# A change to a kernel

A Trainium2 kernel in Tile for eight cores. Each change is traced through the code before it is run; then its result is given, and at the end why.

## The inputs

From the reference program:

~~~python
D_MODEL = 1024
BATCH = 1
SEQ = 128
DEPTH = 1
DEC_BATCH = 1
DEC_SEQ = 1024
PAST_LEN = 128
GRID_W = 64
N_FOURIER_GROUPS = 4
FOURIER_GROUP = D_MODEL // 8
D_FOURIER = N_FOURIER_GROUPS * FOURIER_GROUP
N_HEADS = 8
QK_NOPE = D_MODEL // 16
QK_ROPE = D_MODEL // 32
V_DIM = D_MODEL // 16
Q_RANK = D_MODEL // 4
KV_RANK = D_MODEL // 8
D_ATTN = N_HEADS * V_DIM
ROPE_THETA = 10000.0
EPS = 1e-6
Q_BLOCK = 128
SPLITS = (D_FOURIER, D_FOURIER, Q_RANK, KV_RANK, QK_ROPE, D_ATTN, D_MODEL, D_MODEL)
D_IN = 2 * D_FOURIER + Q_RANK + KV_RANK + QK_ROPE + D_ATTN + 2 * D_MODEL
kernel_name = 'fnet_mla_gated_hybrid_dit_step'
_drawn_inputs = setup_float32
def setup_float32(seed: int = 0) -> dict:
    key = jax.random.key(0)
    ks = jax.random.split(key, 20)
    f32 = jnp.float32
    def nrm(k, shape, scale=1.0):
        return jax.random.normal(k, shape, dtype=f32) * scale
    return {
        'x_prompt': nrm(ks[0], (BATCH, SEQ, D_MODEL)),
        'x_sample': nrm(ks[1], (DEC_BATCH, DEC_SEQ, D_MODEL)),
        'cache_ckv': nrm(ks[2], (DEC_BATCH, DEPTH, PAST_LEN, KV_RANK)),
        'cache_krope': nrm(ks[3], (DEC_BATCH, DEPTH, PAST_LEN, QK_ROPE)),
        'c': nrm(ks[4], (DEC_BATCH, D_MODEL)),
        'c_ctx': nrm(ks[5], (D_MODEL,)),
        'w_ada': nrm(ks[6], (DEPTH, D_MODEL, 3 * D_MODEL), 0.5 * D_MODEL ** -0.5),
        'b_ada': nrm(ks[7], (DEPTH, 3 * D_MODEL), 0.02),
        'w_in': nrm(ks[8], (DEPTH, D_MODEL, D_IN), D_MODEL ** -0.5),
        'q_norm_g': 1.0 + nrm(ks[9], (DEPTH, Q_RANK), 0.02),
        'w_uq': nrm(ks[10], (DEPTH, Q_RANK, N_HEADS * (QK_NOPE + QK_ROPE)), Q_RANK ** -0.5),
        'kv_norm_g': 1.0 + nrm(ks[11], (DEPTH, KV_RANK), 0.02),
        'w_ukv': nrm(ks[12], (DEPTH, KV_RANK, N_HEADS * (QK_NOPE + V_DIM)), KV_RANK ** -0.5),
        'w_f_out': nrm(ks[13], (DEPTH, D_FOURIER, D_MODEL), D_FOURIER ** -0.5),
        'w_a_out': nrm(ks[14], (DEPTH, D_ATTN, D_MODEL), D_ATTN ** -0.5),
        'w_out': nrm(ks[15], (DEPTH, D_MODEL, D_MODEL), D_MODEL ** -0.5),
        'final_norm_g': 1.0 + nrm(ks[16], (D_MODEL,), 0.02),
    }
def setup_float32(seed=0):
    import zlib
    import numpy as np
    out = dict(_drawn_inputs(seed))
    spreads = {}
    factors = {'cache_ckv': 8.0,
     'cache_krope': 8.0,
     'q_norm_g': 8.0,
     'w_uq': 3.951,
     'final_norm_g': 2.857}
    for name, (base, spread) in spreads.items():
        noise = np.random.default_rng([zlib.crc32(name.encode()), seed]).standard_normal(out[name].shape)
        drawn = base * np.exp(spread * noise) if base else spread * noise
        out[name] = __import__('jax').numpy.asarray(drawn.astype(out[name].dtype))
    for name, factor in factors.items():
        out[name] = (out[name] * factor).astype(out[name].dtype)
    return out
def setup_inputs():
    return {k: jnp.asarray(v).astype(jnp.bfloat16) for k, v in setup_float32(0).items()}
~~~

## The kernel

This version passes the check below. Parts that the changes do not touch are left out, as marked.

~~~python
import numpy as np
import concourse.bass as bass
import concourse.tile as tile
from concourse import mybir
from concourse.libnrt import PhysicalAddress
from concourse.kernels.custom_comms.operand import get_peer_info
ALLC = ("core_a", "core_b", "hbm")
G = [list(range(8))]
F32 = mybir.dt.float32
F16 = mybir.dt.float16
BF = mybir.dt.bfloat16
AF = mybir.ActivationFunctionType
ALU = mybir.AluOpType
EPS = 1e-6
QSCALE = 96.0 ** -0.5
def input_shard_spec():
    return {
        "x_prompt": (None, ALLC, None),
        "x_sample": (None, ALLC, None),
        "w_ada": (None, None, ALLC),
        "b_ada": (None, ALLC),
        "w_ukv": (None, None, ("core_a", "core_b")),
    }
def _tables():
    f16 = np.float16
    ident = np.eye(128)
    a = np.arange(128)
    ang = 2 * np.pi * np.outer(a, a) / 128
    blk = np.kron(np.eye(16), np.ones((8, 8)))
    til = np.zeros((128, 128))
    til[0:8] = np.kron(np.ones((1, 16)), np.eye(8))
    for (d, c0, g) in ((0, 8, -1.0), (8, 0, 1.0), (16, 24, -1.0), (24, 16, 1.0)):
        for i in range(8):
            til[96 + c0 + i, d + i] = g
    cst = np.concatenate([ident, np.cos(ang), np.sin(ang), blk, til], 1).astype(f16)
# ... lines 36 to 51 left out
    seq = np.zeros((2, 128, 2, 4, 512), f16)
    pr = np.zeros((2, 128, 2, 64), f16)
# ... lines 54 to 69 left out
def _chip(arm):
    base = arm.logical - arm.logical % 8
    cores = [PhysicalAddress(arm.pa.node_id, arm.pa.rid, pnc) for pnc in range(8)]
    return arm.logical % 8, {q.to_logical() - base: q for q in cores}
def kernel(tc, ins, outs):
# ... lines 75 to 79 left out
    V, A, P, T = nc.vector, nc.scalar, nc.gpsimd, nc.tensor
    from contextlib import ExitStack
    with ExitStack() as st:
        sb = st.enter_context(tc.sbuf_pool(name="sb", bufs=1))
        wk = st.enter_context(tc.sbuf_pool(name="wk", bufs=2))
        pmm = st.enter_context(tc.psum_pool(name="pmm", bufs=2))
        psm = st.enter_context(tc.psum_pool(name="psm", bufs=3))
        pst = st.enter_context(tc.psum_pool(name="pst", bufs=2))
        po = st.enter_context(tc.psum_pool(name="po", bufs=1))
        st.enter_context(tc.manual_schedule())
        def mm(dt=F32, n=512):
            return pmm.tile([128, n], dt, name="mm", tag="mm")
        def m2(dt=F32, n=512):
            return psm.tile([128, n], dt, name="m2", tag="ps")
        def pi(ap):
            return ap.rearrange("q (p i) -> q p i", p=2)
        def ip(ap):
            return ap.rearrange("q (i p) -> q p i", p=2)
        modA = sb.tile([128, 8, 6], F32, name="modA")
        ckvA = sb.tile([128, 8, 144], F16, name="ckvA")
        K = [sb.tile([128, 8, 144], F16, name=f"K{a}") for a in range(2)]
        Kc = [sb.tile([128, 128], F16, name=f"Kc{a}") for a in range(2)]
        Qs = sb.tile([128, 2, 8, 64], F16, name="Qs")
        Qp = sb.tile([128, 2, 8, 8], F16, name="Qp")
        uR = sb.tile([128, 8, 144], BF, name="uR")
        XR = sb.tile([128, 8, 144], BF, name="XR")
        H = sb.tile([128, 2, 8, 160], F16, name="H")
        Mr = sb.tile([128, 8, 144], BF, name="Mr")
        yA = [sb.tile([128, 8, 512], BF, name=f"yA{h}") for h in range(2)]
        yP = sb.tile([128, 8, 128], BF, name="yP")
        hT = H[:, 0]
        cc = st.enter_context(tc.collective(replica_groups=G, shared_outs=[modA[:], ckvA[:], K[0][0:96], K[1][0:96], Qs[0:96], Qp[0:96], uR[:], XR[:], H[:, 1], Mr[:], yA[0][:], yA[1][:], yP[:]], sems=14))
        S = list(cc.sems)
        def gather(out, in_, pat, a2a=False):
            s = S.pop(0)
            inc = cc.remote_dma_broadcast_einops(out, in_, remote_sem=s, **({"rearrange": pat} if a2a else {"repeat": pat}))
            cc.wait_inc(s, inc, acquire=[out])
        def to_peer(out, in_):
            s = S.pop(0)
            for arm in tc.SwitchCoreId([mybir.EngineType.Pool], n=128):
                r, chip = _chip(arm)
                i = get_peer_info(arm.pa, chip[r ^ 1])
                cc.remote_dma(out, in_, remote_sem=s, pid=i.peer_pid, routing_id=i.peer_routing_id, dma_engine_mask=i.peer_dma_mask)
                cc.wait_inc(s, bin(i.peer_dma_mask).count("1"), acquire=[out])
        def to_root(pairs):
            ss_ = [S.pop(0) for _ in pairs]
            for arm in tc.SwitchCoreId([mybir.EngineType.Pool], n=128):
                r, chip = _chip(arm)
                i = get_peer_info(arm.pa, chip[0])
                tot = sum(bin(get_peer_info(q, chip[0]).peer_dma_mask).count("1") for q in chip.values())
                for s, (out, in_) in zip(ss_, pairs):
                    cc.remote_dma(out[:, r, :], in_, remote_sem=s, pid=i.peer_pid, routing_id=i.peer_routing_id, dma_engine_mask=i.peer_dma_mask)
                    if r == 0:
                        cc.wait_inc(s, tot, acquire=[out])
        hist = []
        def sync_dep(a, b):
            tc.add_manual_dep(a.ins, b.ins.name, mybir.DependencyInfo(mybir.DependencyClass.Sync, mybir.DependencyReason.DATA), reason="pace")
        def load(out, in_, lag=2, after=None):
            d = nc.sync.dma_start(out=out, in_=in_)
            if lag and len(hist) >= lag:
                sync_dep(d, hist[-lag])
            if after is not None:
                sync_dep(d, after)
            hist.append(d)
        winv = ins["w_in"][0].rearrange("(k p) n -> p k n", p=128)
        def wtile(name, n, tag=None):
            return sb.tile([128, 8, n], BF, name=name, tag=tag or name)
        def load_w(t, c0, c1, lag=2, after=None):
            for h in range(2):
                load(t[:, 4 * h:4 * h + 4, :], winv[:, 4 * h:4 * h + 4, c0:c1], lag, after)
        xt = sb.tile([128, 1024], BF, name="xt")
        xp = sb.tile([128, 128], BF, name="xp")
        cs = sb.tile([128, 2, 8], BF, name="cs")
        wada = sb.tile([128, 8, 384], BF, name="wada")
        bada = sb.tile([128, 3], BF, name="bada")
        cst = sb.tile([128, 640], F16, name="cst")
        nc.sync.dma_start(out=cs[:, 0, :], in_=ins["c"][0].rearrange("(p k) -> p k", k=8))
        nc.scalar.dma_start(out=cs[:, 1, :], in_=ins["c_ctx"].rearrange("(p k) -> p k", k=8))
        A.preload_act_table_set("natural_log_exp_and_others")
        wadav = ins["w_ada"][0].rearrange("(p k) n -> p k n", k=8)
        nc.sync.dma_start(out=wada[:, 0:4, :], in_=wadav[:, 0:4, :])
        nc.sync.dma_start(out=xt[:], in_=ins["x_sample"][0])
        nc.sync.dma_start(out=wada[:, 4:8, :], in_=wadav[:, 4:8, :])
        nc.sync.dma_start(out=bada[:], in_=ins["b_ada"][0].rearrange("(i m) -> m i", i=3))
        nc.sync.dma_start(out=cst[:], in_=cst_d[:, :])
        nc.sync.dma_start(out=xp[:], in_=ins["x_prompt"][0].rearrange("t (k d) -> (t k) d", k=8))
        ident, dftc = cst[:, 0:128], cst[:, 128:384]
        wlr = wtile("wlr", 416)
        load(wlr[:, 0:4, :], winv[:, 0:4, 1024:1440], 0)
        pid = nc.sync.partition_id()
        par = nc.sync.snap(pid % 2)
        onc = sb.tile([128, 2, 128], BF, name="onc")
        wrm = sb.tile([128, 512], BF, name="wrm")
        epsT = sb.tile([128, 1], F32, name="epsT")
        half = sb.tile([128, 1], F32, name="half")
        ss = sb.tile([128, 2], F32, name="ss")
        nm = sb.tile([128, 2, 5], F16, name="nm")
        Vt = sb.tile([128, 10, 2, 65], BF, name="Vt")
# ... lines 178 to 180 left out
        def warm(n):
            pw_ = po.tile([128, 512], F32, name="pwarm", tag="pr")
            for _ in range(n):
                T.matmul(pw_[:], wrm[:, 0:128], wrm[:], start=True, stop=True)
        warm(10)
        ex = sb.tile([128, 2, 8], F32, name="ex")
# ... lines 187 to 189 left out
        sc16 = sb.tile([128, 8, 2], F16, name="sc16")
# ... lines 191 to 197 left out
        def rows(t, v):
            ap = t[96:97] if v else t[96:128]
            if len(ap.shape) > 2:
                ap = ap.rearrange("p r c -> p (r c)") if len(ap.shape) == 3 else ap.rearrange("p a r c -> p (a r c)")
            P.memset(ap.bitcast(F32), one2 if v else 0.0)
        for t in (Qs, Qp, K[0], Kc[0], K[1], Kc[1]):
            rows(t, 0)
        for t in (K[0], Kc[0], K[1], Kc[1]):
            rows(t, 1)
        junk = sb.tile([128, 1024], BF, name="junk")
        rs = sb.tile([128, 2], F32, name="rs")
        A.activation(junk[:], xt[:], AF.Square, accum_out=ss[:, 0:1])
        A.activation(rs[:, 0:1], ss[:, 0:1], AF.Ln, scale=1.0 / 1024, bias=epsT[:])
        A.activation(rs[:, 0:1], rs[:, 0:1], AF.Exp, scale=-0.5)
        A.activation(junk[:, 0:128], xp[:], AF.Square, accum_out=ss[:, 1:2])
        pa = mm()
        for i in range(3):
            for k in range(8):
                T.matmul(pa[:, 2 * i:2 * i + 2], wada[:, k, i * 128:(i + 1) * 128], sc16[:, k, :], start=(k == 0), stop=(k == 7))
        xh = sb.tile([128, 1024], F16, name="xh")
        xhp = sb.tile([128, 128], F16, name="xhp")
        for h in range(2):
            V.tensor_scalar(xh[:, 512 * h:512 * h + 512], xt[:, 512 * h:512 * h + 512], rs[:, 0:1], None, ALU.mult)
        mods = sb.tile([128, 3, 2], F32, name="mods")
        madd = V.tensor_tensor(mods[:], pa[:, 0:6].rearrange("p (i c) -> p i c", c=2), bada[:].unsqueeze(2).broadcast_to([128, 3, 2]), ALU.add)
        gather(modA[:], mods[:].rearrange("p i c -> p (i c)"), "R p f -> S p R f")
        blk = sb.tile([128, 128], F32, name="blk")
        V.tensor_copy(blk[:], cst[:, 384:512])
        rs_t = sb.tile([128, 145], F32, name="rs_t")
# ... lines 227 to 229 left out
        wuq = sb.tile([128, 2, 8, 96], BF, name="wuq")
        load(wuq[:], ins["w_uq"][0].rearrange("(k p) (h e) -> p k h e", p=128, h=8), 0)
        kg = sb.tile([128, 3], BF, name="kg")
        nc.sync.dma_start(out=kg[:, 0:1], in_=ins["kv_norm_g"][0].rearrange("(k p) -> p k", p=128))
        nc.sync.dma_start(out=kg[:, 1:3], in_=ins["q_norm_g"][0].rearrange("(k p) -> p k", p=128))
        cch = sb.tile([128, 160], BF, name="cch")
        nc.sync.dma_start(out=cch[:, 0:128], in_=ins["cache_ckv"][0, 0])
        nc.sync.dma_start(out=cch[:, 128:160], in_=ins["cache_krope"][0, 0])
        wukv = sb.tile([128, 2, 128], BF, name="wukv")
# ... lines 239 to 242 left out
        wg = [wtile(f"wg{i}", 512) for i in range(2)]
        def load_c(t, c0, step, lag=2):
            off = nc.sync.snap(par * step + c0)
            for h in range(2):
                load(t[:, 4 * h:4 * h + 4, :], winv[:, 4 * h:4 * h + 4, bass.ds(off, 512)], lag)
        load_c(wz, 512, 928)
        tab = sb.tile([128, 4224], F16, name="tab")
        tabv = tab_d[bass.ds(par, 1)].rearrange("a p c -> (a p) c")
        for (c0, c1) in ((0, 2176), (2176, 4224)):
            load(tab[:, c0:c1], tabv[:, c0:c1])
        prt = tab[:, 0:128].rearrange("p (a b) -> p a b", a=2)
        seq = tab[:, 128:4224].rearrange("p (a b c) -> p a b c", a=2, b=4)
        load_c(wg[0], 1952, 1024)
        load_c(wg[1], 2464, 1024, 3)
        wfa = sb.tile([128, 4, 1024], BF, name="wfa")
        def load_fa(name):
            nc.sync.dma_start(out=wfa[:], in_=ins[name][0].rearrange("(k p) n -> p k n", p=128))
        with tc.If(par == 0) as cmp:
            load_fa("w_f_out")
        with cmp.Else():
            load_fa("w_a_out")
        gB = sb.tile([128, 1024], BF, name="gB")
        load(gB[:], ins["final_norm_g"][:].unsqueeze(0).broadcast_to([128, 1024]))
        gP = sb.tile([128, 128], BF, name="gP")
        g8 = sb.tile([8, 128], BF, name="g8")
        load(g8[:], ins["final_norm_g"].rearrange("(k d) -> k d", k=8))
        wo = sb.tile([128, 8, 1024], BF, name="wo")
        wov = ins["w_out"][0].rearrange("(k p) n -> p k n", p=128)
        for h in range(4):
            load(wo[:, 2 * h:2 * h + 2, :], wov[:, 2 * h:2 * h + 2, :], 3)
# ... lines 273 to 280 left out
        pss = pst.tile([128, 512], F32, name="pss", tag="s2")
        T.matmul(pss[:, 0:1], blk[:], ss[:, 1:2], start=True, stop=True)
        A.activation(rs[:, 1:2], pss[:, 0:1], AF.Ln, scale=1.0 / 1024, bias=epsT[:])
        A.activation(rs[:, 1:2], rs[:, 1:2], AF.Exp, scale=-0.5)
        V.tensor_scalar(xhp[:], xp[:], rs[:, 1:2], None, ALU.mult)
        ptp = pst.tile([128, 1024], F16, name="ptp", tag="s2")
        T.transpose(ptp[:, 0:128], xhp[:], ident)
        warm(3)
        mv = modA[:].rearrange("p r (i c) -> p (r i) c", c=2)
        sc1 = sb.tile([128, 8, 2], F32, name="sc1")
        V.tensor_scalar(sc1[:], mv[:, 8:16, :], 1.0, None, ALU.add)
        tpm = sb.tile([128, 8, 16], F32, name="tpm")
        V.tensor_tensor(tpm[:], ptp[:, 0:128].rearrange("q (t k) -> q k t", k=8), sc1[:, :, 1:2].broadcast_to([128, 8, 16]), ALU.mult)
        for kk in range(8):
            pv = pts[kk % 2][:, kk // 2]
# ... lines 296 to 303 left out
        wr = sb.tile([128, 2, 8, 128], BF, name="wr")
        for (d, s, g) in ((96, 72, -1.0), (104, 64, 1.0), (112, 88, -1.0), (120, 80, 1.0)):
            P.tensor_scalar(wr[:, :, :, d:d + 8], wuq[:, :, :, s:s + 8], g, None, ALU.mult)
        kgf = sb.tile([128, 3], F32, name="kgf")
        wkv = sb.tile([128, 2, 2, 64], BF, name="wkv")
        wk_ap = wkv[:, 0].rearrange("c a e -> c (a e)")
        wv_ap = wkv[:, 1].rearrange("c a e -> c (a e)")
        c16 = sb.tile([128, 160], F16, name="c16")
        cT = sb.tile([128, 128], F16, name="cT")
        pl = m2()
# ... lines 314 to 319 left out
        sq = sb.tile([128, 432], BF, name="sq")
        A.activation(sq[:], pl[:, 0:432], AF.Square)
        krs = sb.tile([32, 144], F16, name="krs")
        kr0 = sb.tile([128, 144], F16, name="kr0")
        kt1 = sb.tile([32, 144], F32, name="kt1")
        kt2 = sb.tile([32, 144], F32, name="kt2")
# ... lines 326 to 328 left out
        uS = sb.tile([128, 4, 2, 144], BF, name="uS")
        def u_part(h):
            pu = mm()
            for t in range(2):
                g = 2 * h + t
                for k in range(8):
                    T.matmul(pu[:, t * 144:(t + 1) * 144], wu[:, k, g * 128:(g + 1) * 128], hT[:, k, 0:144], start=(k == 0), stop=(k == 7))
            return pu
        def u_evac(h, pu):
            A.copy(uS[:, 2 * h:2 * h + 2, 0, :], pu[:, 0:288].rearrange("p (a c) -> p a c", a=2))
            P.tensor_copy(uS[:, 2 * h:2 * h + 2, 1, :], uS[:, 2 * h:2 * h + 2, 0, :])
        pn = pst.tile([128, 512], F32, name="pn", tag="s2")
        warm(1)
        pr_ = pst.tile([128, 512], F32, name="pr_", tag="s2")
# ... lines 343 to 346 left out
        rl = sb.tile([128, 288], F32, name="rl")
        A.activation(rl[:], pn[:, 0:288], AF.Ln, bias=epsT[:])
        A.activation(rl[:], rl[:], AF.Exp, scale=-0.5)
        V.tensor_tensor(kt1[:], pk[96:128, 0:144], rope[0:32, :], ALU.mult)
        V.tensor_tensor(kt2[:], pr_[0:32, 0:144], rope[32:64, :], ALU.mult)
        V.tensor_tensor(krs[:], kt1[:], kt2[:], ALU.add)
        warm(2)
        ckvn = sb.tile([128, 144], F16, name="ckvn")
        cqn = sb.tile([128, 2, 144], F16, name="cqn")
        V.scalar_tensor_tensor(ckvn[:], pl[:, 0:144], kgf[:, 0:1], rl[:, 0:144], ALU.mult, ALU.mult)
        for t in range(2):
            V.scalar_tensor_tensor(cqn[:, t, :], pl[:, 144 * (t + 1):144 * (t + 2)], kgf[:, t + 1:t + 2], rl[:, 144:288], ALU.mult, ALU.mult)
        gather(ckvA[:], ckvn[:], "R q c -> S q R c")
        gather(K[0][64:96], krs[:], "R q c -> S q R c")
# ... lines 361 to 363 left out
        qs = sb.tile([96, 8, 2, 64], F16, name="qs")
        qsp = sb.tile([96, 8, 2, 8], F16, name="qsp")
        def sp(ap):
            return ap[:, :, 0:128].rearrange("q a (p i) -> q a p i", p=2)
        def prm(ap):
            return ap[:, :, 128:144].rearrange("q a (p i) -> q a p i", p=2)
        pqs = []
        for j in range(4):
            pq = mm() if j == 0 else (pst.tile([128, 512], F32, name="pq", tag="s2") if j < 3 else m2())
# ... lines 373 to 376 left out
        qts = [sb.tile([128, 2, 144], F16, name=f"qt{j}") for j in range(4)]
        qt2 = [sb.tile([96, 2, 144], F16, name=f"qu{j}") for j in range(4)]
        def q_mult(j):
            V.tensor_tensor(qts[j][64:128], pqs[j][64:128], rope[64:128, :].unsqueeze(1).broadcast_to([64, 2, 144]), ALU.mult)
        def q_rest(j):
            qo = qs[:, 2 * j:2 * j + 2].rearrange("q p a i -> q a p i")
            qpo = qsp[:, 2 * j:2 * j + 2].rearrange("q p a i -> q a p i")
            A.activation(qo[0:64], sp(pqs[j][0:64]), AF.Copy, scale=QSCALE)
            A.activation(qpo[0:64], prm(pqs[j][0:64]), AF.Copy, scale=QSCALE)
            V.tensor_copy(qt2[j][64:96], qts[j][96:128])
            P.tensor_tensor(qo[64:96], sp(qts[j][64:96]), sp(qt2[j][64:96]), ALU.add)
            P.tensor_tensor(qpo[64:96], prm(qts[j][64:96]), prm(qt2[j][64:96]), ALU.add)
        q_mult(0)
        for j in range(4):
# ... lines 391 to 395 left out
        pc = pst.tile([128, 256], F16, name="pc", tag="s2")
# ... lines 397 to 413 left out
        cp = sb.tile([128, 8, 8, 2], F16, name="cp")
        kp = [sb.tile([128, 8, 8, 2], F16, name=f"kp{a}") for a in range(2)]
# ... lines 416 to 423 left out
        for n in range(0, 10, 4):
            pvv = m2()
            m = min(4, 10 - n)
            for t in range(m):
                T.matmul(pvv[:, t * 128:(t + 1) * 128], vs[n + t], wv_ap, start=True, stop=True)
            (V.tensor_copy if n == 4 else A.copy)(Vt[:, n:n + m, :, 0:64], pvv[:, 0:m * 128].rearrange("p (t a e) -> p t a e", t=m, a=2))
        A.preload_act_table_set("exp_and_others")
        gateE = sb.tile([128, 8, 144], F32, name="gateE")
        P.tensor_scalar(gateE[:, :, 0:128], mv[:, 16:24, 0:1].broadcast_to([128, 8, 128]), 0.5, None, ALU.mult)
        P.tensor_scalar(gateE[:, :, 128:144], mv[:, 16:24, 1:2].broadcast_to([128, 8, 16]), 0.5, None, ALU.mult)
        sz = sb.tile([128, 4, 2, 144], BF, name="sz")
        tg = sb.tile([128, 8, 2, 144], F16, name="tg")
        hx = [H[:, :, k, 0:144] for k in range(8)]
        def fillers():
            for g in range(4):
# ... lines 439 to 441 left out
                tz = wk.tile([128, 288], F32, name="tz")
                A.activation(tz[:], pz[:, 0:288], AF.Tanh, scale=0.5)
                zc = wk.tile([128, 288], BF, name="zc")
# ... lines 445 to 454 left out
        fl = fillers()
        def fill(n=1):
            for _ in range(n):
                next(fl, None)
        fill(2)
        Xs = sb.tile([128, 8, 144], BF, name="Xs")
        Xv = Xs[:].rearrange("c (i b) (o t) -> c i b o t", b=2, o=2)
        on = sb.tile([128, 4, 2, 64], F16, name="on")
        onp = sb.tile([64, 2, 64], F16, name="onp")
        QA = [Qs[:, a].rearrange("q r i -> q (r i)") for a in range(2)]
        QP = [Qp[:, a].rearrange("q r i -> q (r i)") for a in range(2)]
        mxs = sb.tile([128, 2, 4, 3], F32, name="mxs")
        KP = [kp[a][:].rearrange("c r i p -> c (r i p)") for a in range(2)]
        UN = [(a, f) for a in range(2) for f in range(2)]
        AX = mybir.AxisListType.X
        def max_step(u, s):
            a, f = UN[u]
            ps = m2()
            if s == 0:
                for t in range(2):
                    q0 = (2 * f + t) * 128
                    T.matmul(ps[:, t * 128:(t + 1) * 128], QA[a][:, q0:q0 + 128], Kc[a][:], start=True, stop=True)
                if f == 0:
                    T.matmul(ps[0:64, 256:384], QP[a][:], KP[a], start=True, stop=True)
                V.tensor_reduce(mxs[:, a, 2 * f:2 * f + 2, 2:3], ps[:, 0:256].rearrange("p (t k) -> p t k", t=2), AX, ALU.max)
                if f == 0:
                    V.tensor_reduce(nm[0:64, a, 4:5], ps[0:64, 256:384], AX, ALU.max, negate=True)
            else:
                t, n = 2 * f + (s - 1) // 2, (s - 1) % 2
                T.matmul(ps[:], QA[a][:, t * 128:(t + 1) * 128], K[a][:, 4 * n:4 * n + 4, 0:128], start=True, stop=True)
                V.tensor_reduce(mxs[:, a, t, n:n + 1], ps[:], AX, ALU.max)
                if s == 4:
                    V.tensor_reduce(nm[:, a, 2 * f:2 * f + 2], mxs[:, a, 2 * f:2 * f + 2, :], AX, ALU.max, negate=True)
        def row(u):
            a, f = UN[u]
            prow = m2(F16, 384)
            for t in range(2):
                T.transpose(prow[0:1, t * 128:(t + 1) * 128], nm[:, a, 2 * f + t:2 * f + t + 1], ident)
            if f == 0:
                T.transpose(prow[0:1, 256:384], nm[:, a, 4:5], ident)
            A.copy(QA[a][96:97, 256 * f:256 * f + 256], prow[0:1, 0:256])
            if f == 0:
                A.copy(QP[a][96:97], prow[0:1, 256:320])
        pov = [None, None]
        pes = {}
        def s_step(u, s):
            a, f = UN[u]
            if f == 0 and s == 0:
                pov[a] = po.tile([128, 5, 65], F32, name="pov", tag="pr")
            pe = wk.tile([128, 512], BF, name="pe", bufs=4)
            s2 = pst.tile([128, 512], F32, name="s2", tag="s2")
# ... lines 506 to 517 left out
        def p_v(u, s):
            a, f = UN[u]
            pe = pes.pop((u, s))
            for j in range(2 if s < 4 else 1):
                kt = 2 * s + j
                for t in range(2):
                    T.matmul(pov[a][:, 2 * f + t, :], pe[:, 256 * j + t * 128:256 * j + (t + 1) * 128], Vt[:, kt, a, :], start=(u % 2 == 0 and kt == 0 and t == 0), stop=(kt == 8), skip_group_check=True)
            if s == 4 and f == 0:
                T.matmul(pov[a][0:64, 4, :], pe[:, 256:320], Vt[:, 9, a, :], start=False, stop=True, skip_group_check=True)
        def norm_o(a):
            rc = wk.tile([128, 5], F32, name="rc")
            p_ = pov[a]
            V.reciprocal(rc[:, 0:4].unsqueeze(2), p_[:, 0:4, 64:65])
            V.reciprocal(rc[0:64, 4:5], p_[0:64, 4, 64:65])
            V.scalar_tensor_tensor(on[:, :, a, :], p_[:, 0:4, 0:64], 0.5, rc[:, 0:4].unsqueeze(2).broadcast_to([128, 4, 64]), ALU.mult, ALU.mult)
            V.tensor_scalar(onp[:, a, :], p_[0:64, 4, 0:64], rc[0:64, 4:5], 0.5, ALU.mult, ALU.mult)
        uc = sb.tile([128, 4, 128], F16, name="uc")
        up = sb.tile([128, 8, 8, 2], F16, name="up")
# ... lines 536 to 538 left out
        ud = sb.tile([128, 5, 256], F16, name="ud")
        def dft_c(n, m):
            pd = mm()
            for t in range(m):
                l = uc[:, n + t] if n + t < 4 else up[:].rearrange("c r i p -> c (r i p)")
                T.matmul(pd[:, t * 256:(t + 1) * 256], l, dftc, start=True, stop=True)
            V.tensor_copy(ud[:, n:n + m, :], pd[:, 0:m * 256].rearrange("p (t f) -> p t f", t=m))
        steps = [(u, s) for u in range(4) for s in range(5)]
        EX, LAG, PV = {}, 7, 2
        for i in range(20 + LAG + PV):
# ... lines 549 to 552 left out
            else:
                fill()
            if 1 <= i < 6 and i % 2:
                fill()
            if i - 6 in (0, 5, 10, 15):
                row((i - 6) // 5)
# ... lines 559 to 565 left out
        pf = m2()
        for cs2 in range(2):
            for r in range(4):
                T.matmul(pf[:], ud[:, r, cs2 * 128:(cs2 + 1) * 128], seq[:, cs2, r, :], start=(cs2 == 0 and r == 0), stop=(cs2 == 1 and r == 3))
        A.activation(Xv[:, :, 0, :, 0:64], pf[:].rearrange("c (i o t) -> c i o t", i=4, o=2), AF.Copy, scale=0.5 / float(np.sqrt(1024 * 128.0)))
        pfp = m2()
        for cs2 in range(2):
            T.matmul(pfp[:, 0:64], ud[:, 4, cs2 * 128:(cs2 + 1) * 128], prt[:, cs2, :], start=(cs2 == 0), stop=(cs2 == 1))
        A.activation(Xv[:, :, 0, :, 64:72], pfp[:, 0:64].rearrange("c (i o t) -> c i o t", i=4, o=2), AF.Copy, scale=0.5 / 128.0)
        pA = m2(F16, 576)
        for t in range(4):
            T.transpose(pA[:, t * 128:(t + 1) * 128], on[:, t].rearrange("q a e -> q (a e)"), ident)
        T.transpose(pA[:, 512:576], onp[:].rearrange("q a e -> q (a e)"), ident[0:64, 0:64])
        pAs = pA[:, 0:512].rearrange("c (i o t) -> c i o t", i=4, o=2)
        pAp = pA[:, 512:576].rearrange("c (i o t) -> c i o t", i=4, o=2)
        for o in range(2):
            V.tensor_copy(Xv[:, :, 1, o, 0:64], pAs[:, :, 1 - o, :])
            V.tensor_copy(Xv[:, :, 1, o, 64:72], pAp[:, :, 1 - o, :])
        gather(XR[:], Xs[:], "R c S i -> S c R i", a2a=True)
        fill(100)
        pgp = mm()
        T.matmul(pgp[:, 0:128], cst[0:8, 512:640], g8[:], start=True, stop=True)
        A.copy(gP[:], pgp[:, 0:128])
        pso = m2(F16, 256)
        T.transpose(pso[:, 0:128], cp[:].rearrange("c r i p -> c (r i p)"), ident)
        T.transpose(pso[:, 128:160], kp[0][64:96].rearrange("c r i p -> c (r i p)"), ident[64:96, 64:96])
        sto = sb.tile([128, 160], BF, name="sto")
        V.tensor_copy(sto[:], pso[:, 0:160])
        nc.sync.dma_start(out=outs[2][0, 0], in_=sto[:, 0:128])
        nc.sync.dma_start(out=outs[3][0, 0], in_=sto[:, 128:160])
        Xm = sb.tile([128, 4, 2, 144], BF, name="Xm")
        M = sb.tile([128, 2, 8, 144], BF, name="M")
        mg = sb.tile([128, 8, 144], BF, name="mg")
        for o in range(2):
            for c0, n, t0 in ((0, 64, 0), (128, 8, 64)):
                V.tensor_tensor(Xm[:, :, o, c0:c0 + 2 * n].rearrange("c g (p i) -> c g p i", p=2),
                                XR[:, :, o * 72 + t0:o * 72 + t0 + n].rearrange("c (g p) i -> c g p i", p=2),
                                sz[:, :, o, c0:c0 + 2 * n].rearrange("c g (p i) -> c g p i", p=2), ALU.mult)
        for n in range(8):
            py = mm()
            for k in range(4):
                T.matmul(py[:, 0:288], wfa[:, k, n * 128:(n + 1) * 128], Xm[:, k].rearrange("c o t -> c (o t)"), start=(k == 0), stop=(k == 3))
            V.scalar_tensor_tensor(M[:, :, n, :], tg[:, n], 1.0, py[:, 0:288].rearrange("p (o c) -> p o c", o=2), ALU.add, ALU.mult)
            if n % 4 == 3:
                to_peer(Mr[:, n - 3:n + 1], M[:, 1, n - 3:n + 1])
        for h in range(2):
            V.tensor_tensor(mg[:, 4 * h:4 * h + 4], M[:, 0, 4 * h:4 * h + 4], Mr[:, 4 * h:4 * h + 4], ALU.add)
        oT = sb.tile([128, 8, 128], F16, name="oT")
        oP = sb.tile([128, 16, 8], F16, name="oP")
        po1 = pst.tile([128, 1024], F16, name="po1", tag="s2")
        tt = sb.tile([128, 1024], F32, name="tt")
        tg2 = sb.tile([128, 1024], F32, name="tg2")
        s3 = sb.tile([128, 4], F32, name="s3")
        r3 = sb.tile([128, 2], F32, name="r3")
        r4 = sb.tile([128, 2], F32, name="r4")
        def o_fin(j, n0, m):
            c0, c1 = n0 * 128, (n0 + m) * 128
            for k in range(n0, n0 + m):
                T.transpose(po1[:, k * 128:(k + 1) * 128], oT[:, k, :], ident)
            V.tensor_tensor(tt[:, c0:c1], po1[:, c0:c1], xt[:, c0:c1], ALU.add)
            A.activation(junk[:, c0:c1], tt[:, c0:c1], AF.Square, accum_out=s3[:, j:j + 1])
            P.tensor_tensor(tg2[:, c0:c1], tt[:, c0:c1], gB[:, c0:c1], ALU.mult)
        GR = ((0, 3), (3, 3), (6, 2))
        pws = [mm(), mm(), m2()]
        for h in range(2):
            for pw, (n0, m) in zip(pws, GR):
                for t in range(m):
                    for k in range(4 * h, 4 * h + 4):
                        T.matmul(pw[:, t * 144:(t + 1) * 144], wo[:, k, (n0 + t) * 128:(n0 + t + 1) * 128], mg[:, k, :], start=(k == 0 and t == 0), stop=(k == 7), skip_group_check=True)
        prev = None
        for j, (n0, m) in enumerate(GR):
            pw = pws[j]
            if prev:
                o_fin(*prev)
            pwv = pw[:, 0:m * 144].rearrange("q (g c) -> q g c", g=m)
            V.tensor_tensor(oT[:, n0:n0 + m].rearrange("q g (i p) -> q g p i", p=2), pwv[:, :, 0:128].rearrange("q g (p i) -> q g p i", p=2),
                            gateE[:, n0:n0 + m, 0:128].rearrange("q g (p i) -> q g p i", p=2), ALU.mult)
            V.tensor_tensor(oP[:, :, n0:n0 + m].rearrange("q (i p) g -> q g p i", p=2), pwv[:, :, 128:144].rearrange("q g (p i) -> q g p i", p=2),
                            gateE[:, n0:n0 + m, 128:144].rearrange("q g (p i) -> q g p i", p=2), ALU.mult)
            prev = (j, n0, m)
        o_fin(*prev)
        po2 = pst.tile([128, 1024], F16, name="po2", tag="s2")
        T.transpose(po2[:, 0:128], oP[:].rearrange("q t k -> q (t k)"), ident)
        ttp = sb.tile([128, 128], F32, name="ttp")
        V.tensor_reduce(r3[:, 0:1], s3[:, 0:3], mybir.AxisListType.X, ALU.add)
        V.tensor_tensor(ttp[:], po2[:, 0:128], xp[:], ALU.add)
        P.tensor_scalar(r3[:, 0:1], r3[:, 0:1], 1.0 / 1024, EPS, ALU.mult, ALU.add)
        P.tensor_tensor(r4[:, 0:1], r3[:, 0:1], half[:], ALU.pow)
        A.activation(junk[:, 0:128], ttp[:], AF.Square, accum_out=s3[:, 3:4])
        ps3 = psm.tile([128, 512], F32, name="ps3", tag="ps")
        T.matmul(ps3[:, 0:1], blk[:], s3[:, 3:4], start=True, stop=True)
        ys = [sb.tile([128, 512], BF, name=f"ys{h}") for h in range(2)]
        V.tensor_scalar(ys[0][:], tg2[:, 0:512], r4[:, 0:1], None, ALU.mult)
        A.activation(ys[1][:], tg2[:, 512:1024], AF.Copy, scale=r4[:, 0:1])
        V.tensor_scalar(r3[:, 1:2], ps3[:, 0:1], 1.0 / 1024, EPS, ALU.mult, ALU.add)
        P.tensor_tensor(r4[:, 1:2], r3[:, 1:2], half[:], ALU.pow)
        yp = sb.tile([128, 128], BF, name="yp")
        V.scalar_tensor_tensor(yp[:], ttp[:], r4[:, 1:2], gP[:], ALU.mult, ALU.mult)
        to_root([(yA[0][:], ys[0][:]), (yA[1][:], ys[1][:]), (yP[:], yp[:])])
        o1 = outs[1][0].rearrange("(r t) d -> t r d", r=8)
        with tc.If(pid == 0):
            nc.sync.dma_start(out=o1[:, :, 0:512], in_=yA[0][:])
            nc.sync.dma_start(out=o1[:, :, 512:1024], in_=yA[1][:])
            nc.sync.dma_start(out=outs[0][0].rearrange("(r t) (k d) -> (t k) r d", r=8, k=8), in_=yP[:])
~~~

## The check

Each version is built for the chip and then run in the instruction-level simulator with its race detector on. The run must end, and the outputs must be finite and agree with the reference within bounds. A version can fail by a data race, a semaphore race, a deadlock, NaN or inf, wrong values, a read of memory that it has not written, or a refusal by the build. The simulator fills memory that was never written with NaN and refuses most reads of bytes that still belong to an earlier tile. Tile gives a tile its slot at its first write; tiles of one tag take their slots in the order in which the code first writes them, while other ready work may be reordered; a deadlock over slots is found when the kernel is built. The race detector takes semaphore waits and drains, with what follows from them, as order. Queue order serves between TensorE's matmuls and transposes, except in the row-tile case below; on another engine it does not order a compute instruction's write after an earlier compute instruction's read, whatever the distance. It also counts as data races, when nothing orders them, two engines on one PSUM bank and 32-partition quadrant, reads included; two matmuls from different row tiles of one tiling mode into one bank and quadrant; and two Pool instructions in which different Q7 cores both read or both write the same 16 partitions, the cores being counted from each operand's start partition. A wait on an engine's compute instruction covers its earlier compute instructions. Most reads of SBUF or PSUM bytes last written under another tensor's name are refused, padding included.

## Change 1, to the kernel above

~~~diff
--- before.py
+++ after.py
@@ -105,10 +105,10 @@
         XR = sb.tile([128, 8, 144], BF, name="XR")
         H = sb.tile([128, 2, 8, 160], F16, name="H")
         Mr = sb.tile([128, 8, 144], BF, name="Mr")
-        yA = [sb.tile([128, 8, 512], BF, name=f"yA{h}") for h in range(2)]
+        yA = [sb.tile([128, 8, 256], BF, name=f"yA{h}") for h in range(4)]
         yP = sb.tile([128, 8, 128], BF, name="yP")
         hT = H[:, 0]
-        cc = st.enter_context(tc.collective(replica_groups=G, shared_outs=[modA[:], ckvA[:], K[0][0:96], K[1][0:96], Qs[0:96], Qp[0:96], uR[:], XR[:], H[:, 1], Mr[:], yA[0][:], yA[1][:], yP[:]], sems=14))
+        cc = st.enter_context(tc.collective(replica_groups=G, shared_outs=[modA[:], ckvA[:], K[0][0:96], K[1][0:96], Qs[0:96], Qp[0:96], uR[:], XR[:], H[:, 1], Mr[:], *[t[:] for t in yA], yP[:]], sems=16))
         S = list(cc.sems)
         def gather(out, in_, pat, a2a=False):
             s = S.pop(0)
@@ -158,11 +158,11 @@
         A.preload_act_table_set("natural_log_exp_and_others")
         wadav = ins["w_ada"][0].rearrange("(p k) n -> p k n", k=8)
         nc.sync.dma_start(out=wada[:, 0:4, :], in_=wadav[:, 0:4, :])
+        nc.sync.dma_start(out=xp[:], in_=ins["x_prompt"][0].rearrange("t (k d) -> (t k) d", k=8))
         nc.sync.dma_start(out=xt[:], in_=ins["x_sample"][0])
         nc.sync.dma_start(out=wada[:, 4:8, :], in_=wadav[:, 4:8, :])
         nc.sync.dma_start(out=bada[:], in_=ins["b_ada"][0].rearrange("(i m) -> m i", i=3))
         nc.sync.dma_start(out=cst[:], in_=cst_d[:, :])
-        nc.sync.dma_start(out=xp[:], in_=ins["x_prompt"][0].rearrange("t (k d) -> (t k) d", k=8))
         ident, dftc = cst[:, 0:128], cst[:, 128:384]
         wlr = wtile("wlr", 416)
         load(wlr[:, 0:4, :], winv[:, 0:4, 1024:1440], 0)
@@ -206,14 +206,19 @@
             rows(t, 1)
         junk = sb.tile([128, 1024], BF, name="junk")
         rs = sb.tile([128, 2], F32, name="rs")
+        A.activation(junk[:, 0:128], xp[:], AF.Square, accum_out=ss[:, 1:2])
         A.activation(junk[:], xt[:], AF.Square, accum_out=ss[:, 0:1])
         A.activation(rs[:, 0:1], ss[:, 0:1], AF.Ln, scale=1.0 / 1024, bias=epsT[:])
         A.activation(rs[:, 0:1], rs[:, 0:1], AF.Exp, scale=-0.5)
-        A.activation(junk[:, 0:128], xp[:], AF.Square, accum_out=ss[:, 1:2])
         pa = mm()
-        for i in range(3):
-            for k in range(8):
-                T.matmul(pa[:, 2 * i:2 * i + 2], wada[:, k, i * 128:(i + 1) * 128], sc16[:, k, :], start=(k == 0), stop=(k == 7))
+        for kh in range(2):
+            for i in range(3):
+                for k in range(4 * kh, 4 * kh + 4):
+                    T.matmul(pa[:, 2 * i:2 * i + 2], wada[:, k, i * 128:(i + 1) * 128], sc16[:, k, :], start=(k == 0 and i == 0), stop=(k == 7), skip_group_check=True)
+            if kh == 0:
+                warm(2)
+        blk = sb.tile([128, 128], F32, name="blk")
+        V.tensor_copy(blk[:], cst[:, 384:512])
         xh = sb.tile([128, 1024], F16, name="xh")
         xhp = sb.tile([128, 128], F16, name="xhp")
         for h in range(2):
@@ -221,8 +226,6 @@
         mods = sb.tile([128, 3, 2], F32, name="mods")
         madd = V.tensor_tensor(mods[:], pa[:, 0:6].rearrange("p (i c) -> p i c", c=2), bada[:].unsqueeze(2).broadcast_to([128, 3, 2]), ALU.add)
         gather(modA[:], mods[:].rearrange("p i c -> p (i c)"), "R p f -> S p R f")
-        blk = sb.tile([128, 128], F32, name="blk")
-        V.tensor_copy(blk[:], cst[:, 384:512])
         rs_t = sb.tile([128, 145], F32, name="rs_t")
         load(wlr[:, 4:8, :], winv[:, 4:8, 1024:1440], 0, madd)
         load(rs_t[:], rs_d[bass.ds(pid, 1)].rearrange("a p c -> (a p) c"), 0)
@@ -284,8 +287,9 @@
         A.activation(rs[:, 1:2], rs[:, 1:2], AF.Exp, scale=-0.5)
         V.tensor_scalar(xhp[:], xp[:], rs[:, 1:2], None, ALU.mult)
         ptp = pst.tile([128, 1024], F16, name="ptp", tag="s2")
+        warm(1)
         T.transpose(ptp[:, 0:128], xhp[:], ident)
-        warm(3)
+        warm(2)
         mv = modA[:].rearrange("p r (i c) -> p (r i) c", c=2)
         sc1 = sb.tile([128, 8, 2], F32, name="sc1")
         V.tensor_scalar(sc1[:], mv[:, 8:16, :], 1.0, None, ALU.add)
@@ -353,9 +357,9 @@
         warm(2)
         ckvn = sb.tile([128, 144], F16, name="ckvn")
         cqn = sb.tile([128, 2, 144], F16, name="cqn")
-        V.scalar_tensor_tensor(ckvn[:], pl[:, 0:144], kgf[:, 0:1], rl[:, 0:144], ALU.mult, ALU.mult)
         for t in range(2):
             V.scalar_tensor_tensor(cqn[:, t, :], pl[:, 144 * (t + 1):144 * (t + 2)], kgf[:, t + 1:t + 2], rl[:, 144:288], ALU.mult, ALU.mult)
+        V.scalar_tensor_tensor(ckvn[:], pl[:, 0:144], kgf[:, 0:1], rl[:, 0:144], ALU.mult, ALU.mult)
         gather(ckvA[:], ckvn[:], "R q c -> S q R c")
         gather(K[0][64:96], krs[:], "R q c -> S q R c")
         gather(K[1][64:96], krs[:], "R q c -> S q R c")
@@ -383,8 +387,8 @@
             qpo = qsp[:, 2 * j:2 * j + 2].rearrange("q p a i -> q a p i")
             A.activation(qo[0:64], sp(pqs[j][0:64]), AF.Copy, scale=QSCALE)
             A.activation(qpo[0:64], prm(pqs[j][0:64]), AF.Copy, scale=QSCALE)
-            V.tensor_copy(qt2[j][64:96], qts[j][96:128])
-            P.tensor_tensor(qo[64:96], sp(qts[j][64:96]), sp(qt2[j][64:96]), ALU.add)
+            A.copy(qt2[j][64:96], qts[j][96:128])
+            V.tensor_tensor(qo[64:96], sp(qts[j][64:96]), sp(qt2[j][64:96]), ALU.add)
             P.tensor_tensor(qpo[64:96], prm(qts[j][64:96]), prm(qt2[j][64:96]), ALU.add)
         q_mult(0)
         for j in range(4):
@@ -428,9 +432,9 @@
                 T.matmul(pvv[:, t * 128:(t + 1) * 128], vs[n + t], wv_ap, start=True, stop=True)
             (V.tensor_copy if n == 4 else A.copy)(Vt[:, n:n + m, :, 0:64], pvv[:, 0:m * 128].rearrange("p (t a e) -> p t a e", t=m, a=2))
         A.preload_act_table_set("exp_and_others")
-        gateE = sb.tile([128, 8, 144], F32, name="gateE")
-        P.tensor_scalar(gateE[:, :, 0:128], mv[:, 16:24, 0:1].broadcast_to([128, 8, 128]), 0.5, None, ALU.mult)
-        P.tensor_scalar(gateE[:, :, 128:144], mv[:, 16:24, 1:2].broadcast_to([128, 8, 16]), 0.5, None, ALU.mult)
+        gBc = sb.tile([128, 8, 128], F16, name="gBc")
+        gPc = sb.tile([128, 8], F32, name="gPc")
+        gRow = sb.tile([128, 1024], F16, name="gRow")
         sz = sb.tile([128, 4, 2, 144], BF, name="sz")
         tg = sb.tile([128, 8, 2, 144], F16, name="tg")
         hx = [H[:, :, k, 0:144] for k in range(8)]
@@ -543,6 +547,29 @@
                 l = uc[:, n + t] if n + t < 4 else up[:].rearrange("c r i p -> c (r i p)")
                 T.matmul(pd[:, t * 256:(t + 1) * 256], l, dftc, start=True, stop=True)
             V.tensor_copy(ud[:, n:n + m, :], pd[:, 0:m * 256].rearrange("p (t f) -> p t f", t=m))
+        P.tensor_scalar(gBc[:], mv[:, 16:24, 0:1].broadcast_to([128, 8, 128]), 0.5, None, ALU.mult)
+        P.tensor_scalar(gPc[:], mv[:, 16:24, 1], 0.5, None, ALU.mult)
+        def g_row(h):
+            pg = mm()
+            for k in range(4):
+                T.matmul(pg[:, k * 128:(k + 1) * 128], gBc[:, 4 * h + k, :], ident, start=True, stop=True)
+            A.copy(gRow[:, 512 * h:512 * h + 512], pg[:])
+        wog = sb.tile([128, 8, 1024], BF, name="wog")
+        def w_gate(k):
+            V.tensor_tensor(wog[:, k, :], wo[:, k, :], gRow[:], ALU.mult)
+        scl = 0.5 / float(np.sqrt(1024 * 128.0))
+        pfs = []
+        def pf_part(cs2):
+            if cs2 == 0:
+                pfs.append(mm())
+            for r in range(4):
+                T.matmul(pfs[0][:], ud[:, r, cs2 * 128:(cs2 + 1) * 128], seq[:, cs2, r, :], start=(cs2 == 0 and r == 0), stop=(cs2 == 1 and r == 3))
+        def pf_out():
+            A.activation(Xv[:, :, 0, :, 0:64], pfs[0][:].rearrange("c (i o t) -> c i o t", i=4, o=2), AF.Copy, scale=scl)
+            pfp = mm()
+            for cs2 in range(2):
+                T.matmul(pfp[:, 0:64], ud[:, 4, cs2 * 128:(cs2 + 1) * 128], prt[:, cs2, :], start=(cs2 == 0), stop=(cs2 == 1))
+            A.activation(Xv[:, :, 0, :, 64:72], pfp[:, 0:64].rearrange("c (i o t) -> c i o t", i=4, o=2), AF.Copy, scale=0.5 / 128.0)
         steps = [(u, s) for u in range(4) for s in range(5)]
         EX, LAG, PV = {}, 7, 2
         for i in range(20 + LAG + PV):
@@ -550,8 +577,12 @@
                 max_step(*steps[i])
             elif i < 23:
                 dft_c(*((0, 2), (2, 2), (4, 1))[i - 20])
-            else:
+            elif i in (23, 27):
                 fill()
+            elif i in (24, 25):
+                pf_part(i - 24)
+            elif i == 26:
+                pf_out()
             if 1 <= i < 6 and i % 2:
                 fill()
             if i - 6 in (0, 5, 10, 15):
@@ -563,15 +594,7 @@
                 if i - LAG - PV == 9:
                     norm_o(0)
         norm_o(1)
-        pf = m2()
-        for cs2 in range(2):
-            for r in range(4):
-                T.matmul(pf[:], ud[:, r, cs2 * 128:(cs2 + 1) * 128], seq[:, cs2, r, :], start=(cs2 == 0 and r == 0), stop=(cs2 == 1 and r == 3))
-        A.activation(Xv[:, :, 0, :, 0:64], pf[:].rearrange("c (i o t) -> c i o t", i=4, o=2), AF.Copy, scale=0.5 / float(np.sqrt(1024 * 128.0)))
-        pfp = m2()
-        for cs2 in range(2):
-            T.matmul(pfp[:, 0:64], ud[:, 4, cs2 * 128:(cs2 + 1) * 128], prt[:, cs2, :], start=(cs2 == 0), stop=(cs2 == 1))
-        A.activation(Xv[:, :, 0, :, 64:72], pfp[:, 0:64].rearrange("c (i o t) -> c i o t", i=4, o=2), AF.Copy, scale=0.5 / 128.0)
+        fill(1)
         pA = m2(F16, 576)
         for t in range(4):
             T.transpose(pA[:, t * 128:(t + 1) * 128], on[:, t].rearrange("q a e -> q (a e)"), ident)
@@ -582,10 +605,6 @@
             V.tensor_copy(Xv[:, :, 1, o, 0:64], pAs[:, :, 1 - o, :])
             V.tensor_copy(Xv[:, :, 1, o, 64:72], pAp[:, :, 1 - o, :])
         gather(XR[:], Xs[:], "R c S i -> S c R i", a2a=True)
-        fill(100)
-        pgp = mm()
-        T.matmul(pgp[:, 0:128], cst[0:8, 512:640], g8[:], start=True, stop=True)
-        A.copy(gP[:], pgp[:, 0:128])
         pso = m2(F16, 256)
         T.transpose(pso[:, 0:128], cp[:].rearrange("c r i p -> c (r i p)"), ident)
         T.transpose(pso[:, 128:160], kp[0][64:96].rearrange("c r i p -> c (r i p)"), ident[64:96, 64:96])
@@ -593,6 +612,17 @@
         V.tensor_copy(sto[:], pso[:, 0:160])
         nc.sync.dma_start(out=outs[2][0, 0], in_=sto[:, 0:128])
         nc.sync.dma_start(out=outs[3][0, 0], in_=sto[:, 128:160])
+        for h in range(2):
+            g_row(h)
+        fill(100)
+        pgp = mm()
+        T.matmul(pgp[:, 0:128], cst[0:8, 512:640], g8[:], start=True, stop=True)
+        A.copy(gP[:], pgp[:, 0:128])
+        pws = [m2(), m2()]
+        for h in range(2):
+            T.matmul(pws[h][:], ident, xt[:, 512 * h:512 * h + 512], start=True, stop=False)
+        for k in range(4):
+            w_gate(k)
         Xm = sb.tile([128, 4, 2, 144], BF, name="Xm")
         M = sb.tile([128, 2, 8, 144], BF, name="M")
         mg = sb.tile([128, 8, 144], BF, name="mg")
@@ -608,62 +638,53 @@
             V.scalar_tensor_tensor(M[:, :, n, :], tg[:, n], 1.0, py[:, 0:288].rearrange("p (o c) -> p o c", o=2), ALU.add, ALU.mult)
             if n % 4 == 3:
                 to_peer(Mr[:, n - 3:n + 1], M[:, 1, n - 3:n + 1])
-        for h in range(2):
-            V.tensor_tensor(mg[:, 4 * h:4 * h + 4], M[:, 0, 4 * h:4 * h + 4], Mr[:, 4 * h:4 * h + 4], ALU.add)
-        oT = sb.tile([128, 8, 128], F16, name="oT")
+            if n % 2:
+                w_gate(4 + n // 2)
+            if n == 6:
+                V.tensor_tensor(mg[:, 0:4], M[:, 0, 0:4], Mr[:, 0:4], ALU.add)
+        V.tensor_tensor(mg[:, 4:8], M[:, 0, 4:8], Mr[:, 4:8], ALU.add)
         oP = sb.tile([128, 16, 8], F16, name="oP")
-        po1 = pst.tile([128, 1024], F16, name="po1", tag="s2")
-        tt = sb.tile([128, 1024], F32, name="tt")
-        tg2 = sb.tile([128, 1024], F32, name="tg2")
         s3 = sb.tile([128, 4], F32, name="s3")
-        r3 = sb.tile([128, 2], F32, name="r3")
-        r4 = sb.tile([128, 2], F32, name="r4")
-        def o_fin(j, n0, m):
-            c0, c1 = n0 * 128, (n0 + m) * 128
-            for k in range(n0, n0 + m):
-                T.transpose(po1[:, k * 128:(k + 1) * 128], oT[:, k, :], ident)
-            V.tensor_tensor(tt[:, c0:c1], po1[:, c0:c1], xt[:, c0:c1], ALU.add)
-            A.activation(junk[:, c0:c1], tt[:, c0:c1], AF.Square, accum_out=s3[:, j:j + 1])
-            P.tensor_tensor(tg2[:, c0:c1], tt[:, c0:c1], gB[:, c0:c1], ALU.mult)
-        GR = ((0, 3), (3, 3), (6, 2))
-        pws = [mm(), mm(), m2()]
-        for h in range(2):
-            for pw, (n0, m) in zip(pws, GR):
-                for t in range(m):
-                    for k in range(4 * h, 4 * h + 4):
-                        T.matmul(pw[:, t * 144:(t + 1) * 144], wo[:, k, (n0 + t) * 128:(n0 + t + 1) * 128], mg[:, k, :], start=(k == 0 and t == 0), stop=(k == 7), skip_group_check=True)
-        prev = None
-        for j, (n0, m) in enumerate(GR):
-            pw = pws[j]
-            if prev:
-                o_fin(*prev)
-            pwv = pw[:, 0:m * 144].rearrange("q (g c) -> q g c", g=m)
-            V.tensor_tensor(oT[:, n0:n0 + m].rearrange("q g (i p) -> q g p i", p=2), pwv[:, :, 0:128].rearrange("q g (p i) -> q g p i", p=2),
-                            gateE[:, n0:n0 + m, 0:128].rearrange("q g (p i) -> q g p i", p=2), ALU.mult)
-            V.tensor_tensor(oP[:, :, n0:n0 + m].rearrange("q (i p) g -> q g p i", p=2), pwv[:, :, 128:144].rearrange("q g (p i) -> q g p i", p=2),
-                            gateE[:, n0:n0 + m, 128:144].rearrange("q g (p i) -> q g p i", p=2), ALU.mult)
-            prev = (j, n0, m)
-        o_fin(*prev)
+        r3 = sb.tile([128, 4], F32, name="r3")
+        pp = po.tile([128, 8, 16], F32, name="pp", tag="pr")
+        def w_main(kh):
+            for h in range(2):
+                for k in range(4 * kh, 4 * kh + 4):
+                    T.matmul(pws[h][:], mg[:, k, 0:128].rearrange("c (p i) -> c i p", p=2), wog[:, k, 512 * h:512 * h + 512], start=False, stop=(k == 7))
+        def w_prompt(kh):
+            for n in range(8):
+                for k in range(4 * kh, 4 * kh + 4):
+                    T.matmul(pp[:, n, :], wo[:, k, n * 128:(n + 1) * 128], mg[:, k, 128:144], start=(k == 0 and n == 0), stop=(k == 7), skip_group_check=True)
+        w_main(0)
+        w_prompt(0)
+        w_main(1)
+        w_prompt(1)
+        A.activation(junk[:, 0:512], pws[0][:], AF.Square, accum_out=s3[:, 0:1])
+        P.tensor_scalar(r3[:, 0:1], s3[:, 0:1], 1.0 / 1024, EPS, ALU.mult, ALU.add)
+        A.activation(junk[:, 512:1024], pws[1][:], AF.Square, accum_out=s3[:, 1:2])
+        P.tensor_scalar(r3[:, 1:2], s3[:, 1:2], 1.0 / 1024, r3[:, 0:1], ALU.mult, ALU.add)
+        P.tensor_tensor(r3[:, 1:2], r3[:, 1:2], half[:], ALU.pow)
+        ys = [sb.tile([128, 256], BF, name=f"ys{h}") for h in range(4)]
+        for h in range(4):
+            c0 = 256 * (h % 2)
+            V.scalar_tensor_tensor(ys[h][:], pws[h // 2][:, c0:c0 + 256], r3[:, 1:2], gB[:, 256 * h:256 * h + 256], ALU.mult, ALU.mult)
+        to_root([(yA[h][:], ys[h][:]) for h in range(4)])
+        V.tensor_tensor(oP[:].rearrange("q (i p) n -> q n p i", p=2), pp[:].rearrange("q n (p i) -> q n p i", p=2),
+                        gPc[:].unsqueeze(2).unsqueeze(3).broadcast_to([128, 8, 2, 8]), ALU.mult)
         po2 = pst.tile([128, 1024], F16, name="po2", tag="s2")
         T.transpose(po2[:, 0:128], oP[:].rearrange("q t k -> q (t k)"), ident)
         ttp = sb.tile([128, 128], F32, name="ttp")
-        V.tensor_reduce(r3[:, 0:1], s3[:, 0:3], mybir.AxisListType.X, ALU.add)
         V.tensor_tensor(ttp[:], po2[:, 0:128], xp[:], ALU.add)
-        P.tensor_scalar(r3[:, 0:1], r3[:, 0:1], 1.0 / 1024, EPS, ALU.mult, ALU.add)
-        P.tensor_tensor(r4[:, 0:1], r3[:, 0:1], half[:], ALU.pow)
         A.activation(junk[:, 0:128], ttp[:], AF.Square, accum_out=s3[:, 3:4])
-        ps3 = psm.tile([128, 512], F32, name="ps3", tag="ps")
+        ps3 = pst.tile([128, 512], F32, name="ps3", tag="s2")
         T.matmul(ps3[:, 0:1], blk[:], s3[:, 3:4], start=True, stop=True)
-        ys = [sb.tile([128, 512], BF, name=f"ys{h}") for h in range(2)]
-        V.tensor_scalar(ys[0][:], tg2[:, 0:512], r4[:, 0:1], None, ALU.mult)
-        A.activation(ys[1][:], tg2[:, 512:1024], AF.Copy, scale=r4[:, 0:1])
-        V.tensor_scalar(r3[:, 1:2], ps3[:, 0:1], 1.0 / 1024, EPS, ALU.mult, ALU.add)
-        P.tensor_tensor(r4[:, 1:2], r3[:, 1:2], half[:], ALU.pow)
+        V.tensor_scalar(r3[:, 2:3], ps3[:, 0:1], 1.0 / 1024, EPS, ALU.mult, ALU.add)
+        P.tensor_tensor(r3[:, 3:4], r3[:, 2:3], half[:], ALU.pow)
         yp = sb.tile([128, 128], BF, name="yp")
-        V.scalar_tensor_tensor(yp[:], ttp[:], r4[:, 1:2], gP[:], ALU.mult, ALU.mult)
-        to_root([(yA[0][:], ys[0][:]), (yA[1][:], ys[1][:]), (yP[:], yp[:])])
+        V.scalar_tensor_tensor(yp[:], ttp[:], r3[:, 3:4], gP[:], ALU.mult, ALU.mult)
+        to_root([(yP[:], yp[:])])
         o1 = outs[1][0].rearrange("(r t) d -> t r d", r=8)
         with tc.If(pid == 0):
-            nc.sync.dma_start(out=o1[:, :, 0:512], in_=yA[0][:])
-            nc.sync.dma_start(out=o1[:, :, 512:1024], in_=yA[1][:])
+            for h in range(4):
+                nc.sync.dma_start(out=o1[:, :, 256 * h:256 * h + 256], in_=yA[h][:])
             nc.sync.dma_start(out=outs[0][0].rearrange("(r t) (k d) -> (t k) r d", r=8, k=8), in_=yP[:])
~~~

### Trace

1. Hunks in order.
- yA becomes four [128,8,256] tiles; sems 14 to 16.
- The xp load and its Square move earlier.
- pa runs in two k-halves with one start, with warm(2) between them; the blk copy moves up.
- One warm moves before the ptp transpose.
- ckvn goes after cqn.
- The qt2 copy goes to ScalarE and one q add to VectorE.
- gateE is replaced by gBc, gPc and gRow.
- New g_row, wog/w_gate, pf_part/pf_out (tag mm). Fills and pgp move.
- pws becomes two ps banks seeded by x.
- mg is split, with its first half at n==6.
- The output projection is turned round, with pp on tag pr. r4, oT, tt, tg2 and po1 go. to_root is called twice.

2. Early moves. xp has its own tile and one DMA, so its Square waits for that load only. junk is overwritten by two ScalarE instructions and never read. blk waits for cst, whose load waits for nothing on VectorE; the second wlr load waits for madd, but it is behind cst. No cycle.

3. pa: do three column groups with a single start survive? Trip kh=0,i=0,k=0 has start=True and clears the bank's bits. i=1,k=0 finds clear bits in columns 2:4 and overwrites; k=1 adds. In kh=1 every matmul adds, and i=2,k=7 ends. The Trainium skill (PSUM) states this as the working idiom for groups in disjoint columns. warm(2) writes tag pr, another bank. The sum is unchanged.

4. q_rest. `A.copy(qt2[j][64:96], qts[j][96:128])` moves 32 partitions from quadrant 3 to quadrant 2, and its source is written by q_mult(j), issued before it on VectorE. The VectorE add reads qts and qt2, both from partition 64, so the different-quadrant hazard does not arise. Pool keeps the qpo add, whose operands all start at 64. VectorE waits for ScalarE, which waits only for an earlier VectorE instruction: no ring.

5. Semaphores. Printed gathers: modA, ckvA, K0, K1, XR; Qs, Qp and uR are in partly omitted code, and so is the to_peer of H. The old total fits 8 gathers + 3 to_peer + 3 to_root = 14. New: 8+3+4+1 = 16. Each wait has its own semaphore, and the total is all eight cores' mask counts as before. Core 0's Pool waits for each yA in turn; the other cores' sends do not need core 0's yp, so its later pow is only delayed.

6. Gate algebra. gBc[p,k,m] = 0.5·gate of feature p in chunk k. With it stationary and ident moving, out[m,n] = gBc[n,k,m], so gRow[m,128k+n] is that feature's gate in every row, as wog needs. Four starts in one bank are harmless since each product is complete. h=0 fills 0:512, h=1 fills 512:1024. w_gate(0..3) run before the n loop; n=1,3,5,7 give k=4,5,6,7. All precede w_main(0), and wo remains unscaled for w_prompt.

7. pf. dft_c writes ud rows 0-1, 2-3, 4 at i=20,21,22; pf_part runs at 24 and 25, pf_out at 26. The start is at cs2=0,r=0, the stop at cs2=1,r=3. Can pfp wait for a slot that only a later fill frees? pfs takes one mm slot and pfp the other; a filler holding a pz across a yield would be needed. fillers is partly omitted, so this stays unestablished; the printed part consumes pz through tz directly. fill(100) still completes sz and tg before Xm and M.

8. PSUM tags at the tail. pso, then pws[0], pws[1] are the last ps tiles, since ps3 moved to s2. py uses mm and pp uses pr after pov[1], which norm_o(1) has read. Thus pws can stay open through the n loop. The seed is ident^T·xt = xt with start=True; w_main adds with start=False and stops at k=7. No other start hits those banks. The fp16 and bf16 pairing also occurs in pa.

9. w_main. The stationary `c (p i) -> c i p` gives 64×2 = 128 columns, output row 2i+p, the token order that oT formerly produced. Column step is inside the partition, so dim 0 remains the partition. Eight k products plus x equal the old tt, except for rounding of gRow to fp16 and wog to bf16, which is of the size already present.

10. w_prompt. First trip n=0,k=0 clears pp's bank; n=1..7,k=0 overwrite their own 16 columns; the second half adds. oP multiplies by gPc, which is per feature and chunk, and scatters p,i as the old code did. One PSUM input only.

11. Is mg at n==6 early or stuck? Mr[:,0:4] comes from to_peer at n==3, and each core sends before it waits. VectorE waits for its Pool, which waits for the peer's send, itself dependent on n≤3 only. Second half follows n==7 and its own exchange.

12. Norm. s3[:,0] and s3[:,1] are separate; r3[:,0] = s0/1024+eps, then r3[:,1] = s1/1024 + r3[:,0], then pow. The pointer scalar is fp32 in SBUF on the same partitions, so each Q7 core reads its own rows. VectorE reads pws only after r3[:,1], which follows both ScalarE reads, so no two readers meet in a bank. r3[:,2] and [:,3] are written before use. ys h takes bank h//2, columns 0 or 256, with matching gB columns and o1 columns.

13. Space. Added bytes: gBc 2048, gRow 2048, wog 16384, gPc 32, r3 8: 20520. Removed: gateE 4608, oT 2048, tt 4096, tg2 4096, r4 8: 14856. Net +5664. yA stays 16384 and ys 2048. The printed tiles with wu and wz as separate 8192-byte tiles come to roughly 209000 of about 212992 before the change, which with the net would go slightly over. The declarations of wu and wz are left out and wtile takes a tag, so sharing with an earlier weight would free several KiB. The total cannot be formed; this remains the main open risk.

14. Weighing. No certain fault appears in order, values, semaphores or PSUM slots. The riskiest new access is the long-open pws accumulation; with ps3 moved to tag s2, pws are the last ps tiles. A build refusal over SBUF space is the most likely failure, then a slot cycle through fillers. The forecast is a pass, with space as the reservation.

Verdict before the run: it passes the check (chance of passing: 70 in 100).

### Result

The version was refused by the build.

~~~text
AssertionError: matmul: the stationary operand (lhsT) lowers to [[1152, 128], [1, 64], [64, 2]], which must be a [K, M] pattern with exactly one free dimension (got 3 dims including the partition dim); slice or rearrange lhsT so its free dims merge (the compiler back end: "RHS AP can only have one free dimension")
~~~

## Why change 1 failed

Another version passed the same check. Against the failing version (the hunks that bear on the fault; 4 others are left out):

~~~diff
--- before.py
+++ after.py
@@ -625,7 +625,13 @@
             w_gate(k)
         Xm = sb.tile([128, 4, 2, 144], BF, name="Xm")
         M = sb.tile([128, 2, 8, 144], BF, name="M")
-        mg = sb.tile([128, 8, 144], BF, name="mg")
+        mg = sb.tile([128, 8, 128], BF, name="mg")
+        mgp = sb.tile([128, 8, 16], BF, name="mgp")
+        def mg_add(k):
+            V.tensor_tensor(mg[:, k:k + 2].rearrange("c k (i p) -> c k p i", p=2), M[:, 0, k:k + 2, 0:128].rearrange("c k (p i) -> c k p i", p=2),
+                            Mr[:, k:k + 2, 0:128].rearrange("c k (p i) -> c k p i", p=2), ALU.add)
+        def mgp_add(k):
+            P.tensor_tensor(mgp[:, k:k + 4], M[:, 0, k:k + 4, 128:144], Mr[:, k:k + 4, 128:144], ALU.add)
         for o in range(2):
             for c0, n, t0 in ((0, 64, 0), (128, 8, 64)):
                 V.tensor_tensor(Xm[:, :, o, c0:c0 + 2 * n].rearrange("c g (p i) -> c g p i", p=2),
@@ -641,8 +647,12 @@
             if n % 2:
                 w_gate(4 + n // 2)
             if n == 6:
-                V.tensor_tensor(mg[:, 0:4], M[:, 0, 0:4], Mr[:, 0:4], ALU.add)
-        V.tensor_tensor(mg[:, 4:8], M[:, 0, 4:8], Mr[:, 4:8], ALU.add)
+                mg_add(0)
+                mg_add(2)
+        mgp_add(0)
+        mg_add(4)
+        mg_add(6)
+        mgp_add(4)
         oP = sb.tile([128, 16, 8], F16, name="oP")
         s3 = sb.tile([128, 4], F32, name="s3")
         r3 = sb.tile([128, 4], F32, name="r3")
@@ -650,11 +660,11 @@
         def w_main(kh):
             for h in range(2):
                 for k in range(4 * kh, 4 * kh + 4):
-                    T.matmul(pws[h][:], mg[:, k, 0:128].rearrange("c (p i) -> c i p", p=2), wog[:, k, 512 * h:512 * h + 512], start=False, stop=(k == 7))
+                    T.matmul(pws[h][:], mg[:, k, :], wog[:, k, 512 * h:512 * h + 512], start=False, stop=(k == 7))
         def w_prompt(kh):
             for n in range(8):
                 for k in range(4 * kh, 4 * kh + 4):
-                    T.matmul(pp[:, n, :], wo[:, k, n * 128:(n + 1) * 128], mg[:, k, 128:144], start=(k == 0 and n == 0), stop=(k == 7), skip_group_check=True)
+                    T.matmul(pp[:, n, :], wo[:, k, n * 128:(n + 1) * 128], mgp[:, k, :], start=(k == 0 and n == 0), stop=(k == 7), skip_group_check=True)
         w_main(0)
         w_prompt(0)
         w_main(1)
~~~

The call that the message rejects is in `w_main`: `T.matmul(pws[h][:], mg[:, k, 0:128].rearrange("c (p i) -> c i p", p=2), wog[...])`. Here `mg` is the stationary operand. It is a `[128, 8, 144]` tile, so a partition row holds 8·144 = 1152 elements. The slice of 128 columns, split as p=2, i=64 and then swapped, has i at step 1 with count 64 and p at step 64 with count 2. That is exactly the printed `[[1152, 128], [1, 64], [64, 2]]`. For the two free dims to merge, the outer step would have to be the inner step times the inner count, 64·2 = 128; it is 1. The message states the rule: lhsT must be a [K, M] pattern with exactly one free dimension.

The repair moves the permutation to where the data is written. `mg_add` writes `mg[:, k:k + 2].rearrange("c k (i p) -> c k p i", p=2)`, so columns already lie in i-then-p order. `w_main` then reads `mg[:, k, :]`, one run of 128. The prompt columns go to `mgp`, written by `mgp_add` and read in `w_prompt` as the moving operand. This cures the fault: the operand is now legal and the token order 2i+p is kept.

On a chip. The build refuses this version, so no program exists and nothing reaches a chip.

The trace in hindsight. Step 9 went wrong. It quotes the permuted stationary operand and says of its layout only "Column step is inside the partition, so dim 0 remains the partition." That tests only the partition rule; it assumes that a stationary operand may have two free dims that do not merge. Writing the pattern out would have shown steps 1 and 64 with counts 64 and 2. The old projection read `wo[:, k, ...]` as stationary, one run, and kept every p/i permutation for VectorE writes such as the one into `oT`. `mg` was then the moving operand, as `mg[:, k, :]`.

Step 14 therefore named the wrong riskiest access, and its likeliest refusal, SBUF space, is not what this build reported.

Steps 5 and 11 also misread the waits, though not in a way that bears on this refusal. `cc.wait_inc` as called here only declares that a semaphore will gain a count and holds no engine. So step 5's "Core 0's Pool waits for each yA in turn" is false: core 0's later accesses of those buffers wait. Step 11's "VectorE waits for its Pool, which waits for the peer's send" is false too: the VectorE read of `Mr` itself waits for the count, and the conclusion that nothing is stuck still holds.

Step 8's "Thus pws can stay open" stands: the passing version keeps those tiles open in the same way. Step 6's stationary `gBc[:, 4 * h + k, :]` is a single run and legal.

To carry over. When a change makes a rearranged view the stationary operand of a matmul, write out its step and count pairs and check that the free dims merge into one. If they do not, store the data in the permuted order when it is produced.
